# A change to a kernel

A Trainium2 kernel in Tile. Each change is traced through the code before it is run; then its result is given, and at the end why.

## The inputs

From the reference program:

~~~python
D_MODEL = 1024
BATCH = 1
SEQ = 512
DEPTH = 2
HEAD_DIM = 64
SB_HEADS = D_MODEL // HEAD_DIM
SW_Q_HEADS = D_MODEL // HEAD_DIM
SW_KV_HEADS = max(1, SW_Q_HEADS // 8)
SW_GROUP = SW_Q_HEADS // SW_KV_HEADS
SW_IN = (SW_Q_HEADS + 2 * SW_KV_HEADS) * HEAD_DIM
WINDOW = 128
BLOCK = 128
ROPE_THETA = 500000.0
ROT_DIM = HEAD_DIM // 4
D_FF = ((8 * D_MODEL // 3 + 255) // 256) * 256
N_MIXERS = 2
N_SB_LAYERS = (DEPTH + 1) // 2
N_SW_LAYERS = DEPTH // 2
EPS = 1e-6
DEPTH_2 = 1
CHUNK = 64
N_META = 16
N_PAD = CHUNK - N_META
SSD_EXPAND = 2
SSD_D_INNER = SSD_EXPAND * D_MODEL
SSD_HEAD_DIM = 64
SSD_N_HEADS = SSD_D_INNER // SSD_HEAD_DIM
SSD_N_GROUPS = 8
SSD_HEADS_PER_GROUP = SSD_N_HEADS // SSD_N_GROUPS
SSD_D_STATE = 128
SSD_CONV_W = 4
SSD_CONV_DIM = SSD_D_INNER + 2 * SSD_N_GROUPS * SSD_D_STATE
SC_WIDTH = D_MODEL
SC_CONV_W = 3
N_BRANCH = 2
PEER_HEADS = 8
PEER_N_KEYS = 128
PEER_N_EXPERTS = PEER_N_KEYS * PEER_N_KEYS
PEER_D_KEY = 256
PEER_TOPK = 16
def setup_inputs(seed=0):
    out = dict(first_inputs(seed))
    for name, value in second_inputs(seed + 1).items():
        if name != "x":
            out[name + "_2"] = value
    return out
def setup_inputs(seed=0):
    import zlib
    import numpy as np
    out = dict(_drawn_inputs(seed))
    spreads = {}
    factors = {'sw_q_gain': 7.105,
     'sw_k_gain': 7.379,
     'sw_sinks': 45.138,
     'ssd_conv_b_2': 5.909,
     'ssd_d_2': 16.78,
     'ssd_norm_2': 4.543,
     'ln_ffn_2': 3.38}
    for name, (base, spread) in spreads.items():
        noise = np.random.default_rng([zlib.crc32(name.encode()), seed]).standard_normal(out[name].shape)
        drawn = base * np.exp(spread * noise) if base else spread * noise
        out[name] = __import__('jax').numpy.asarray(drawn.astype(out[name].dtype))
    for name, factor in factors.items():
        out[name] = (out[name] * factor).astype(out[name].dtype)
    return out
~~~

## The kernel

This version passes the check below. Parts that the changes do not touch are left out, as marked.

~~~python
import math
from contextlib import ExitStack, contextmanager
import concourse.bass as bass
import numpy as np
import concourse.tile as tile
from concourse import mybir
F32 = mybir.dt.float32
F32R = mybir.dt.float32r
BF = mybir.dt.bfloat16
I32 = mybir.dt.int32
U32 = mybir.dt.uint32
AF = mybir.ActivationFunctionType
# ... lines 13 to 27 left out
class Kernel:
    def __init__(self, tc, ctx, ins, sections):
# ... lines 30 to 34 left out
        self.main = ctx.enter_context(tc.tile_pool(name="main", bufs=1))
        self.wp = ctx.enter_context(tc.tile_pool(name="wp", bufs=1))
        self.chunks = []
        for name, first, n in sections:
            for c in range(n):
                self.chunks.append((name, first + c))
# ... lines 41 to 75 left out
    def conv_chunk(self):
# ... lines 77 to 80 left out
        if i < len(self.chunks):
            while self.n_dma <= min(i + self.RAW - 2, len(self.chunks) - 1):
# ... lines 83 to 89 left out
    def lower(self, i):
        if i in self.raw:
            hi, lo = self.cv[i]
            self.lo_engine.tensor_tensor(lo, self.raw.pop(i), hi.bitcast(F32), op=OP.subtract)
    def convert_ahead(self):
        i = (self.pos - 1) // 8
        while self.n_cv <= min(i + self.CV - 1, len(self.chunks)):
            self.conv_chunk()
    def take(self, name, n=1, ahead=True):
# ... lines 99 to 102 left out
        if o == 0:
            self.cv.pop(i - 2, None)
# ... lines 105 to 116 left out
    def split(self, pool, src, tag, bufs, n=T, lo_engine=None):
# ... lines 118 to 127 left out
    def norm_tile(self, k, squares=True):
# ... lines 129 to 134 left out
        nc.scalar.activation(hi, x, AF.Copy, scale=g)
# ... lines 136 to 150 left out
    def rsqrt_guess(self, ms, n, parts=128):
# ... lines 152 to 155 left out
        nc.scalar.activation(halves(ln, ms), ms, AF.Ln, bias=self.eps[:parts])
        nc.scalar.activation(r0, ln, AF.Exp, scale=-0.5)
        return ln, r0
    def rsqrt_refine(self, pool, ms, n, tag, guess, bufs=1, parts=128):
# ... lines 160 to 166 left out
    def rsqrt(self, pool, ms, n, tag, bufs=1, parts=128):
        return self.rsqrt_refine(pool, ms, n, tag, self.rsqrt_guess(ms, n, parts), bufs, parts)
    def norm_end(self, psum, tag, bufs=None):
# ... lines 170 to 176 left out
    def ffn(self, i, j, ahead, side=iter(()), late=False):
        nc, tc = self.nc, self.tc
        gu, dn = f"gu{i}{j}", f"dn{i}{j}"
        with tc.tile_pool(name=self.name("ffn"), bufs=1, reuse_waits="tile") as sb, \
                tc.tile_pool(name=self.name("ffnp"), bufs=2, space=PSUM, reuse_waits="tile") as ps:
            for half in range(2):
                act = []
                for f in range(FH):
# ... lines 185 to 200 left out
                    act.append(self.split(sb, ru, f"act{f}", 1))
                    next(side, None)
# ... lines 203 to 218 left out
class SB(Kernel):
    def consts(self):
# ... lines 221 to 223 left out
        nc.gpsimd.iota(it, pattern=[[1, 128]], base=0, channel_multiplier=-1, allow_small_or_imprecise_dtypes=True)
# ... lines 225 to 249 left out
    def sb_attention(self, ahead):
        nc, tc = self.nc, self.tc
        mm = nc.tensor.matmul
        with tc.tile_pool(name="sb", bufs=1, reuse_waits="tile") as sb, \
# ... lines 254 to 282 left out
            def vproj(c, banks=None):
                w = []
                def evac(u, p):
                    for e in range(2):
# ... lines 287 to 290 left out
                        nc.scalar.activation(to[:, :, 0::3], src, AF.Copy, scale=r)
# ... lines 292 to 294 left out
                for u in range(2):
                    p = bank("pj") if banks is None else banks[u]
                    for k in range(KD):
                        if u == 0:
                            w.append(self.take("sbv", 2, ahead=k < 4))
# ... lines 300 to 331 left out
            def score(h):
# ... lines 333 to 345 left out
                nc.scalar.activation(a, zz, AF.Abs)
                nc.scalar.activation(a, a, AF.Exp, scale=-1.0)
                nc.scalar.activation(a, a, AF.Ln, bias=1.0)
# ... lines 349 to 450 left out
def blocks(w, order):
    K, M = w.shape
    b = np.asarray(w).reshape(K // 128, 128, M // 128, 128)
    ks = np.array([o[0] for o in order])
    ms = np.array([o[1] for o in order])
    g = b.transpose(0, 2, 1, 3)[ks, ms].reshape(len(order) // 8, 8, 128, 128)
    return np.ascontiguousarray(g.transpose(0, 2, 1, 3)).reshape(len(order) // 8, 128, 1024)
def sb_out_order():
    order, done = [], {}
    for group in SB_OUT.values():
        for d, p0, p1 in group:
            order += [(p, d) for p in range(p0, p1)]
            done[d] = p1
    return order + [(p, d) for d in range(8) for p in range(done.get(d, 0), 8)]
def sb_sections():
    out = [("sbqk", 0, 2), ("sbv", 0, 2), ("sbqk", 2, 1)]
    q = 3
    for n in SB_FILL:
        if n < 16:
            out.append(("sbqk", q, 1))
            q += 1
        else:
            out.append(("sbv", 2 * (n - 16), 2))
# ... lines 474 to 479 left out
SW_SLOT = [("normed", 3), ("scales", -1), ("normed_end", 3), ("rope", 3), ("values", -3), ("fill", 1), ("weights",
           -2), ("out", 0), ("weights", -1), ("score", 0), ("values", -2), ("score", 1), ("scales", 0), ("fill", 0),
# ... lines 482 to 489 left out
def shape_constants():
# ... lines 491 to 504 left out
    at, cols = {}, []
    n = 0
    for name, v in parts.items():
        at[name] = slice(n, n + v.shape[1])
        n += v.shape[1]
        cols.append(v.astype(np.float32))
    return np.ascontiguousarray(np.concatenate(cols, 1)), at
class SW(SB):
    def rope_tables(self, sb):
# ... lines 514 to 529 left out
        for bits in (5, 13, 21, 29):
            c = math.floor(rest * 2 ** bits) / 2.0 ** bits
            cs.append(c)
            rest -= c
        cs.append(rest)
# ... lines 535 to 555 left out
    def sw_attention(self, ahead):
        nc, tc = self.nc, self.tc
        mm = nc.tensor.matmul
        with tc.tile_pool(name="sw", bufs=1, reuse_waits="tile") as sb:
# ... lines 560 to 564 left out
            with tc.tile_pool(name="swps", bufs=1, space=PSUM, reuse_waits="tile") as ps:
# ... lines 566 to 629 left out
                def spread_keys():
                    st["kd"] = []
                    for g in range(2):
# ... lines 633 to 639 left out
                        st["kd"].append((kh, kl))
# ... lines 641 to 647 left out
                def score(h):
# ... lines 649 to 667 left out
                    nc.scalar.activation(es, neg, AF.Exp, bias=sink[:, h:h + 1])
                    for n in range(4):
                        nc.scalar.activation(s[:, n], s[:, n], AF.Exp, bias=neg[:, n:n + 1], accum_out=den[:, n:n + 1])
# ... lines 671 to 680 left out
                def weights(h):
# ... lines 682 to 740 left out
                heads = {"score": score, "scales": scales, "weights": weights, "values": values}
# ... lines 742 to 773 left out
        a, self.at = shape_constants()
# ... lines 775 to 778 left out
def sw_out_order():
    order, done = [], {}
    for group in SW_OUT.values():
        for d, p0, p1 in group:
            order += [(p, d) for p in range(p0, p1)]
            done[d] = p1
    return order + [(p, d) for ds in SW_LAST for d in ds for p in range(done.get(d, 0), 8)]
# ... lines 786 to 825 left out
class Mix(SW):
# ... lines 827 to 832 left out
    def mix(self, ahead):
# ... lines 834 to 836 left out
        with ExitStack() as ctx:
# ... lines 838 to 849 left out
            def project(section, is_wide, evac):
                p = wide()
                for k in range(KD):
# ... lines 853 to 861 left out
                    if k == 3:
                        while late:
                            late.pop(0)()
# ... lines 865 to 879 left out
            with ExitStack() as ssd_ctx:
# ... lines 881 to 884 left out
                nc.gpsimd.iota(it, pattern=[[1, 128]], base=0, channel_multiplier=-1,
# ... lines 886 to 896 left out
                def proj_group(g):
                    G[g] = {}
                    def conv(which, ct, bufs):
                        def evac(p):
# ... lines 901 to 904 left out
                            nc.scalar.activation(c, t[:, 3:], AF.Identity, scale=w[:, 3:4], bias=self.col("convb", ct))
# ... lines 906 to 910 left out
                            late.append(taps)
# ... lines 912 to 936 left out
                def scan(g):
# ... lines 938 to 1018 left out
                    def post(i):
# ... lines 1020 to 1024 left out
                        post_in.append((y, sq))
# ... lines 1026 to 1050 left out
                def normed(g):
# ... lines 1052 to 1057 left out
                    for i in range(2):
# ... lines 1059 to 1063 left out
                        d["y"].append((hi, lo))
# ... lines 1065 to 1073 left out
                while late:
                    late.pop(0)()
# ... lines 1076 to 1080 left out
                for g in range(NG):
                    parts = [proj_group(g + 1) if g + 1 < NG else take_n(sc_gen, 12)]
                    if g:
                        parts.append(out_group(g - 1))
# ... lines 1085 to 1094 left out
            for i in range(3, KD):
                ysc3.append((tile(f"yscH{i}", T, dt=F32R), tile(f"yscL{i}", T, dt=F32R)))
            for _ in sc_gen:
                pass
            while late:
                late.pop(0)()
            self.lo_engine = v
            mg = []
            for d in range(KD):
                gates = []
                for i in range(2):
                    def evac(p):
# ... lines 1107 to 1109 left out
                        gates.append(t)
# ... lines 1111 to 1118 left out
                mg.append(self.split(sb, gates[0], f"mg{d}", 1))
# ... lines 1120 to 1126 left out
    def scan_steps(self, wide, bank, ah, al, dcol, elb, ones1):
        nc, tc = self.nc, self.tc
        mm, v = nc.tensor.matmul, nc.vector
        with tc.tile_pool(name="dts", bufs=1, reuse_waits="tile") as ds:
# ... lines 1131 to 1136 left out
            bias, alog = hp[:, 0:1], hp[:, 1:2]
# ... lines 1138 to 1157 left out
            nc.scalar.activation(a, dt, AF.Abs, bias=bias)
            nc.scalar.activation(a, a, AF.Exp, scale=-1.0)
            nc.scalar.activation(a, a, AF.Ln, bias=1.0)
            nc.scalar.activation(ea, alog, AF.Exp)
            yield
            v.tensor_scalar(ac, dt, bias, 0.0, op0=OP.add, op1=OP.max)
# ... lines 1164 to 1170 left out
            for s, e in zip(STARTS, ENDS):
                nc.scalar.activation(a[:, s:e], ac[:, s:e], AF.Exp, scale=-1.0, bias=ac[:, e - 1:e])
# ... lines 1173 to 1188 left out
    def short_conv(self, project, scaled, late, ysc):
# ... lines 1190 to 1192 left out
        for i in range(KD):
# ... lines 1194 to 1204 left out
            nc.scalar.activation(a, t["c"][:, NM:], AF.Copy, scale=w[:, 2:3])
            v.scalar_tensor_tensor(a, t["c"][:, NM - 1:TM - 1], w[:, 1:2], a, op0=OP.mult, op1=OP.add)
            v.scalar_tensor_tensor(a, t["c"][:, NM - 2:TM - 2], w[:, 0:1], a, op0=OP.mult, op1=OP.add)
            def finish(p):
# ... lines 1209 to 1212 left out
                late.append(lambda: v.tensor_tensor(lo, a, hi.bitcast(F32), op=OP.subtract))
# ... lines 1214 to 1234 left out
def mix_sections():
    out = [("grp", 0, 6)]
    for g in range(8):
        out.append(("grp", 6 * g + 6, 6) if g < 7 else ("sc", 0, 6))
        if g:
            out.append(("so", 2 * (g - 1), 2))
# ... lines 1241 to 1251 left out
NJ = 128
TG = 32
G0 = 128
TD = T - G0
ROWS = 5
NH = 16
class Peer(Mix):
    def peer(self, out):
# ... lines 1260 to 1262 left out
        with ExitStack() as ctx:
            dram = ctx.enter_context(tc.tile_pool(name="spill", bufs=1, space=DRAM))
            sd = [dram.tile([128, TD], F32, name=f"sd{j}", tag=f"sd{j}") for j in range(NJ)]
            gd = dram.tile([TD // TG, 128, NJ, TG], F32, name="gd")
            keep = ctx.enter_context(tc.tile_pool(name="peer", bufs=1, reuse_waits="tile"))
            rcol = keep.tile([128, 8], F32, name="rcolp")
            routed = {t: keep.tile([128, 3, 128], F32, name=f"routed{t}") for t in range(1, 4)}
            iota = keep.tile([128, 128], F32, name="iota")
            nc.gpsimd.iota(iota, pattern=[[1, 128]], base=0, channel_multiplier=0, allow_small_or_imprecise_dtypes=True)
# ... lines 1272 to 1274 left out
            rp = ctx.enter_context(tc.tile_pool(name="rowbuf", bufs=ROWS, reuse_waits="tile"))
# ... lines 1276 to 1278 left out
            ps = actx.enter_context(tc.tile_pool(name="peerps", bufs=2, space=PSUM, reuse_waits="tile"))
# ... lines 1280 to 1304 left out
            def key_scores(m, q):
# ... lines 1306 to 1311 left out
                for t in range(4):
                    waiting.append((sv[t][:, m], si[t][:, m], s[:, t * 128:t * 128 + 128], 128))
            def some_top16(n):
                top16([waiting.pop(0) for _ in range(min(n, len(waiting)))])
            def normalise(k):
# ... lines 1317 to 1319 left out
                nc.scalar.activation(first, first, AF.Copy, scale=self.ngain[:, k:k + 1])
# ... lines 1321 to 1347 left out
            for k in range(KD):
# ... lines 1349 to 1351 left out
                nc.scalar.activation(hi, hn[:, k], AF.Copy, scale=g)
                v.scalar_tensor_tensor(lo, hn[:, k], g, hi.bitcast(F32), op0=OP.mult, op1=OP.subtract)
                xn.append((hi, lo))
            stay, late = {}, {}
            def experts():
                held = []
                def finish(j):
                    if held:
                        if j < NJ - NH:
                            s = sp.tile([128, TD], F32, name=self.name("s"), tag="s")
                        else:
                            s = stay[j] = late["hp"].tile([128, TD], F32, name=f"stay{j}")
                        nc.scalar.activation(s, held.pop(0), AF.Gelu)
                        self.table_now = None
                        if j < NJ - NH:
                            nc.sync.dma_start(sd[j], s)
                for j in range(NJ):
# ... lines 1369 to 1372 left out
                    held.append(p)
                    yield
                finish(NJ - 1)
            def candidates(ts):
                pend = None
                for h in range(8):
                    for i in range(0, len(ts), 2):
                        jobs = []
                        for t in ts[i:i + 2]:
# ... lines 1382 to 1384 left out
                            jobs.append((cs[t][:, h], ci[t][:, h], c.rearrange("p a b -> p (a b)"), 256))
# ... lines 1386 to 1392 left out
            def decode(ts):
                gate, part, found = {}, {}, {}
                def softmax(t):
                    g = gate[t] = gate0 if t == 0 else new("g3")
                    g3 = g.rearrange("p (h k) -> p h k", h=8)
                    v.tensor_tensor(g3, cs[t], cs[t][:, :, 0:1].to_broadcast([128, 8, 16]), op=OP.subtract)
                    self.table("natural_log_exp_and_others")
                    nc.scalar.activation(g, g, AF.Exp, scale=rcol[:, 2 * t:2 * t + 1])
                def normalised(t):
                    g3 = gate[t].rearrange("p (h k) -> p h k", h=8)
                    den = rt.tile([128, 8], F32, name=self.name("den"), tag="den")
                    v.tensor_reduce(den, g3, axis=AX.X, op=OP.add)
                    v.reciprocal(den, den)
                    v.tensor_tensor(g3, g3, den[:, :, None].to_broadcast([128, 8, 16]), op=OP.mult)
                def digits(t, half):
                    c = ci[t].rearrange("p h k -> p (h k)")
                    iu, fl = new("iu", U32), new("fl")
                    if half == 0:
                        v.tensor_scalar(iu, c, 4, None, op0=OP.logical_shift_right)
                    else:
                        v.tensor_scalar(iu, c, 15, None, op0=OP.bitwise_and)
                    v.tensor_copy(fl, iu)
                    sf = rt.tile([128, 8, 16], F32, name=self.name("sf"), tag="sf", bufs=2)
                    v.tensor_copy(sf, si[t][:, half::2])
                    eq = rt.tile([128, 128, 16], F32, name=self.name("eq"), tag="eq", bufs=2)
                    part[t, half] = fl, sf, eq
                def match(t, half, q):
                    fl, sf, eq = part[t, half]
                    r = slice(q * 64, q * 64 + 64)
                    v.tensor_tensor(eq[:, r], fl[:, r, None].to_broadcast([128, 64, 16]),
                                    iota[:, None, :16].to_broadcast([128, 64, 16]), op=OP.is_equal)
                    if t == 0:
                        e = eq[:, r].rearrange("p (h k) i -> p h k i", h=4)
                        v.tensor_tensor(e, e, sf[:, 4 * q:4 * q + 4, None, :].to_broadcast([128, 4, 16, 16]), op=OP.mult)
                        return
                    for h in range(4 * q, 4 * q + 4):
                        e = eq[:, h * 16:h * 16 + 16]
                        nc.gpsimd.tensor_tensor(e, e, sf[:, h, None, :].to_broadcast([128, 16, 16]), op=OP.mult)
                def reduce(t, half):
                    eq = part.pop((t, half))[2]
                    i = found[t, half] = new(f"i{half}")
                    v.tensor_reduce(i, eq, axis=AX.X, op=OP.add)
                items = [(t, half) for t in ts for half in range(2)]
                for n in range(len(items) + 2):
                    if n < len(items):
                        t, half = items[n]
                        digits(t, half)
                        if half == 0:
                            softmax(t)
                        yield 0.8
                        match(t, half, 0)
                        yield 1.3
                    if 1 <= n <= len(items):
                        reduce(*items[n - 1])
                        yield 2.3
                    if n < len(items):
                        match(t, half, 1)
                        yield 1.3
                    if n < len(items) and half == 1:
                        normalised(t)
                        yield 0.6
                    if n >= 2 and items[n - 2][1] == 1:
                        u = items[n - 2][0]
                        transposed(u, [found.pop((u, 0)), found.pop((u, 1)), gate.pop(u)])
                        yield 1.3
                    elif n >= 1 and items[n - 1] == (0, 1):
                        i1, i2 = found.pop((0, 0)), found.pop((0, 1))
                        v.scalar_tensor_tensor(rows, i2, 128.0, i1, op0=OP.mult, op1=OP.add)
                        return
            def transposed(t, srcs):
                p = bank("g")
                for n, src in enumerate(srcs):
                    nc.tensor.transpose(p[:, n * 128:n * 128 + 128], src, self.idf)
                r = routed[t]
                nc.scalar.copy(r, p[:, :384].rearrange("p (a b) -> p a b", a=3))
            def gates():
                route.close()
                late["hp"] = ctx.enter_context(tc.tile_pool(name="stay", bufs=1, reuse_waits="tile"))
                with tc.tile_pool(name="gates", bufs=2, reuse_waits="tile") as gp:
                    stage, stores = {}, []
                    U = {}
                    def hot(n):
# ... lines 1475 to 1482 stand in the diff
                                            op0=OP.is_equal, op1=OP.mult)
                        U[n] = [a, b]
                    def multiply(n):
                        a, b = U[n]
                        p = bank("g").rearrange("p (t j) -> p t j", t=4)
                        for i in range(4):
                            mm(p[:, i], a[:, i], b[:, i], start=i == 0, stop=i == 3)
                        U[n] = p
                    def place(n):
                        o = 4 * n % TG
                        if o == 0:
                            stage["g"] = gp.tile([128, NJ, TG], F32, name=self.name("gs"), tag="gs")
                        g = stage["g"]
                        nc.scalar.copy(g[:, :, o:o + 4].rearrange("p j t -> p t j"), U.pop(n))
                        if o + 4 == TG:
                            for j in range(0, NJ, 32):
                                stores.append((4 * n // TG, j, g))
                    def store():
                        if stores:
                            b, j, g = stores.pop(0)
                            nc.sync.dma_start(gd[b, :, j:j + 32], g[:, j:j + 32])
                    N = TD // 4
                    for n in range(N + 2):
                        for f, lag in ((place, 2), (hot, 0), (multiply, 1)):
                            if 0 <= n - lag < N:
                                f(n - lag)
                        store()
                        yield 1.6
                    while stores:
                        store()
                        yield 0.5
            tables = {0: self.ins["ur"], 1: self.ins["pv"].rearrange("j p c -> (j p) c")}
            flight, issued = [], [0]
            def issue():
                i = issued[0]
                if i >= 256:
                    return
                issued[0] += 1
                r = rp.tile([128, D], F32, name=self.name("row"), tag="row")
                nc.gpsimd.indirect_dma_start(out=r, out_offset=None, in_=tables[i // 128],
                                             in_offset=bass.IndirectOffsetOnAxis(ap=rows[:, i % 128:i % 128 + 1], axis=0))
                flight.append(r)
            def gathered():
                for _ in range(ROWS - 1):
                    issue()
                yield 0
                for i in range(128):
                    r = flight.pop(0)
                    v.tensor_tensor_reduce(r, r, tok["h"], 1.0, 0.0, OP.mult, OP.add, dots[:, i:i + 1])
                    issue()
                    yield 1.4
                nc.scalar.activation(dots, dots, AF.Gelu)
                self.table_now = None
                v.tensor_tensor(dots, dots, gate0, op=OP.mult)
                acc = tok["o"] = tp.tile([128, D], F32, name="toko", tag="tok")
                for i in range(128):
                    r = flight.pop(0)
                    if i == 0:
                        v.tensor_scalar(acc, r, dots[:, :1], None, op0=OP.mult)
                    else:
                        v.scalar_tensor_tensor(acc, r, dots[:, i:i + 1], acc, op0=OP.mult, op1=OP.add)
                    issue()
                    yield 1.4
            def second_phase():
                fin = ctx.enter_context(tc.tile_pool(name="fin", bufs=1, reuse_waits="tile"))
                lnf = late["lnf"] = fin.tile([128, D], F32, name="lnf")
                late["fin"] = fin
                lf = self.ins["ln_final"]
                nc.sync.dma_start(lnf, bass.AP(tensor=lf.tensor, offset=lf.offset, ap=[[0, 128], [1, D]]))
                late["bp"] = self.more = ctx.enter_context(tc.tile_pool(name="phaseb", bufs=4, reuse_waits="tile"))
# ... lines 1553 to 1560 stand in the diff
                        p = bank("g")
                        for k in range(4):
                            nc.tensor.transpose(p[:, k * 128:k * 128 + 128],
                                                self.x[4 * i + k][:, t * 128:t * 128 + 128], self.idf)
                        turned.append(p)
                    for t in range(4):
# ... lines 1567 to 1572 stand in the diff
                yield 1.0
            fetched, ready, weights = [], [], {}
            order = list(range(NJ - NH, NJ)) + list(range(NJ - NH))
            def fetch_gates(n):
                if 8 * n < NJ:
                    j = order[8 * n]
# ... lines 1579 to 1598 stand in the diff
                lo = bp.tile([128, TD], F32R, name=self.name("al"), tag="al", bufs=3)
                nc.scalar.copy(hi, s)
                v.tensor_tensor(lo, s, hi.bitcast(F32), op=OP.subtract)
                ready.append((hi, lo))
                if n % 8 == 7:
                    del weights[n // 8]
                    fetch_gates(n // 8 + 2)
            def routing():
                key_scores(15, last)
                while waiting:
                    some_top16(4)
                    yield 5.7
                yield from candidates([0])
                yield from decode([0])
                state["gather"] = True
                yield from candidates([1, 2, 3])
                self.lo_engine = v
                yield from decode([1, 2, 3])
                yield 1.0
                state["hot"] = True
                yield from gates()
                yield from second_phase()
            def run(side, budget):
                while budget > 0:
                    budget -= next(side, 1e9)
                return budget
            state = {"gather": False, "hot": False}
            side, lines, credit, owed = routing(), gathered(), 0.0, 0.0
# ... lines 1627 to 1633 stand in the diff
                pass
            actx.close()
            ps = ctx.enter_context(tc.tile_pool(name="outps", bufs=1, space=PSUM, reuse_waits="tile"))
            acc = {t: [ps.tile([128, T], F32, name=f"o{t}{i}") for i in range(2)] for t in range(1, 4)}
            fin, lnf = late["fin"], late["lnf"]
            def products(j, t, a, w, i):
                c = slice(t * 128 - G0, t * 128 - G0 + 128)
                self.mm3(acc[t][i], (a[0][:, c], a[1][:, c]), w[i], j == 0, j == NJ - 1)
            def finished(t, parts):
                ms = fin.tile([128, 6], F32, name=self.name("ms"), tag="ms", bufs=2)
                sq = [self.main.tile([128, TM], F32, name=self.name("sqf"), tag=f"xl{2 * t + i}")[:, :T] for i in range(2)]
                for i in range(2):
                    h = self.x[4 * i + t]
                    v.tensor_tensor(h, h, parts[i](), op=OP.add)
                    nc.scalar.activation(sq[i], h, AF.Square, accum_out=ms[:, 4 + i:5 + i])
                v.tensor_scalar(ms[:, 0:1], ms[:, 4:5], ms[:, 5:6], 1.0 / D, op0=OP.add, op1=OP.mult)
                nc.scalar.activation(ms[:, 2:3], ms[:, 0:1], AF.Ln, bias=self.eps)
                nc.scalar.activation(ms[:, 2:3], ms[:, 2:3], AF.Exp, scale=-0.5)
                v.scalar_tensor_tensor(ms[:, 3:4], ms[:, 0:1], EPS, ms[:, 2:3], op0=OP.add, op1=OP.mult)
                v.scalar_tensor_tensor(ms[:, 3:4], ms[:, 3:4], -0.5, ms[:, 2:3], op0=OP.mult, op1=OP.mult)
                v.scalar_tensor_tensor(ms[:, 3:4], ms[:, 3:4], 1.5, ms[:, 2:3], op0=OP.add, op1=OP.mult)
                for i in range(2):
                    c = slice(i * 512, i * 512 + 512)
                    v.scalar_tensor_tensor(sq[i], self.x[4 * i + t], ms[:, 3:4], lnf[:, c], op0=OP.mult, op1=OP.mult)
                    nc.sync.dma_start(out[t * 128:t * 128 + 128, c], sq[i])
            END = NJ - 3
            left = None
            for j in range(END):
                self.lo_engine = v
                a = ready.pop(0)
                w = [self.take("pv", 4) for _ in range(2)]
                for t in range(1, 4):
                    for i in range(2):
                        products(j, t, a, w, i)
                fetch(j + 6)
                prepare(j + 2)
                owed = run(lines, owed + 1.5)
            for _ in lines:
                pass
            prepare(NJ - 1)
            last = [(j, ready.pop(0), [self.take("pv", 4) for _ in range(2)]) for j in range(END, NJ)]
            self.table("natural_log_exp_and_others")
            finished(0, [lambda i=i: tok["o"][:, i * 512:i * 512 + 512] for i in range(2)])
            for t in range(1, 4):
                def closed(i):
                    for j, a, w in last:
                        products(j, t, a, w, i)
                    return acc[t][i]
                finished(t, [lambda i=i: closed(i) for i in range(2)])
def pack_peer(w_q, keys, u, vv):
    wq = blocks(w_q, [(k, m) for m in range(16) for k in range(8)])
    kt = np.ascontiguousarray(np.asarray(keys).reshape(16, 128, 128).transpose(2, 0, 1))
    u = np.asarray(u).reshape(128, 128, 8, 128)
    pu = np.ascontiguousarray(u.transpose(1, 3, 2, 0)).reshape(128, 128, 1024)
    ur = np.ascontiguousarray(u.transpose(1, 0, 2, 3)).reshape(16384, 1024)
    pv = np.ascontiguousarray(np.asarray(vv).reshape(128, 128, 1024).transpose(1, 0, 2))
    return wq, kt, pu, ur, pv
PEER_SECTIONS = [("wq", 0, 16), ("pu", 0, 128), ("pv", 128 - NH, NH), ("pv", 0, 128 - NH)]
def shapes_and_order():
    order = [("gu00", 0, 22), ("dn00", 0, 11), ("gu00", 22, 22), ("dn00", 11, 11)]
    order += sb_sections()
    for n in ("01", "10"):
        order += [("gu" + n, 0, 22), ("dn" + n, 0, 11), ("gu" + n, 22, 22), ("dn" + n, 11, 11)]
    order += [("sw", 0, 10), ("swo", 0, 8), ("gu11", 0, 22), ("dn11", 0, 11), ("gu11", 22, 22), ("dn11", 11, 11)]
    return order + mix_sections() + PEER_SECTIONS
def body(tc, ins, out):
    with ExitStack() as ctx:
        ctx.enter_context(tc.manual_schedule())
        k = Peer(tc, ctx, ins, shapes_and_order())
        nc = tc.nc
        k.load_cols()
        gains = [k.col("gains", 8 * i, 8) for i in range(6)]
        def then(gain, wide=False):
            def ahead(i):
                if i == 0:
                    k.norm_begin(gain, wide)
                k.norm_tile(i)
            return ahead
        k.norm_begin(gains[0])
        k.dma_chunk()
# ... lines 1714 to 1766 left out
~~~

## The check

Each version is built for the chip and then run in the instruction-level simulator with its race detector on. The run must end, and the outputs must be finite and agree with the reference within bounds. A version can fail by a data race, a semaphore race, a deadlock, NaN or inf, wrong values, a read of memory that it has not written, or a refusal by the build. The simulator fills memory that was never written with NaN and refuses most reads of bytes that still belong to an earlier tile. Tile gives a tile its slot at its first write; tiles of one tag take their slots in the order in which the code first writes them, while other ready work may be reordered; a deadlock over slots is found when the kernel is built.

## Change 1, to the kernel above

~~~diff
--- before.py
+++ after.py
@@ -1475,8 +1475,10 @@
                         t0 = G0 + 4 * n
                         r, o = routed[t0 // 128], t0 % 128
                         a = gp.tile([128, 4, 128], F32, name=self.name("oh1"), tag="oh1", bufs=3)
-                        for i in range(4):
+                        for i in range(3):
                             nc.gpsimd.tensor_scalar(a[:, i], iota, r[:, 0, o + i:o + i + 1], None, op0=OP.is_equal)
+                        nc.scalar.activation(a[:, 3], iota, AF.Abs, bias=r[:, 0, o + 3:o + 4], scale=-1.0)
+                        nc.scalar.activation(a[:, 3], a[:, 3], AF.Relu, bias=1.0, scale=-1.0)
                         b = gp.tile([128, 4, 128], F32, name=self.name("oh2"), tag="oh2", bufs=3)
                         for i in range(4):
                             v.tensor_scalar(b[:, i], iota, r[:, 1, o + i:o + i + 1], r[:, 2, o + i:o + i + 1],
@@ -1553,8 +1555,6 @@
                 self.RAW = 6
                 for n in range(2):
                     fetch_gates(n)
-                for n in range(6):
-                    fetch(n)
                 for i in range(2):
                     turned = []
                     for t in range(4):
@@ -1567,6 +1567,8 @@
                         nc.scalar.copy(self.x[4 * i + t], turned[t])
                     yield 0.5
                 yield 1.0
+                while len(stay) < 2:
+                    yield 2.0
                 prepare(0)
                 yield 1.0
                 prepare(1)
@@ -1579,20 +1581,15 @@
                     g = weights[n] = late["bp"].tile([128, TD // TG, 8, TG], F32, name=self.name("g"), tag="g", bufs=2)
                     nc.sync.dma_start(g, gd[:, :, j:j + 8].rearrange("b p j t -> p b j t"))
             def fetch(n):
-                if n >= NJ:
-                    return
-                j = order[n]
-                if j in stay:
-                    s = stay[j]
-                else:
+                if NH <= n < NJ:
                     s = self.main.tile([128, TM], F32, name=self.name("s"), tag=f"xh{n % KD}")[:, :TD]
-                    nc.sync.dma_start(s, sd[j])
-                fetched.append(s)
+                    nc.sync.dma_start(s, sd[order[n]])
+                    fetched.append(s)
             def prepare(n):
                 if n >= NJ:
                     return
                 bp = late["bp"]
-                s, g = fetched.pop(0), weights[n // 8][:, :, n % 8]
+                s, g = stay.pop(order[n]) if n < NH else fetched.pop(0), weights[n // 8][:, :, n % 8]
                 by = s.rearrange("p (a b) -> p a b", b=TG)
                 v.tensor_tensor(by, by, g, op=OP.mult)
                 hi = bp.tile([128, TD], F32R, name=self.name("ah"), tag="ah", bufs=3)
@@ -1627,7 +1624,7 @@
             for _ in experts():
                 if state["gather"]:
                     owed = run(lines, owed + (1.9 if state["hot"] else 1.3))
-                    credit = run(side, credit + (1.95 if state["hot"] else 2.6))
+                    credit = run(side, credit + (2.1 if state["hot"] else 2.9))
                 else:
                     credit = run(side, credit + 4.2)
             for _ in side:
~~~

### Trace

1. The diff, in order:
 - `hot`: the fourth one-hot column `a[:, 3]` of tag `oh1` moves from one GpSimd op to two ScalarE activations (Abs, then Relu in place), with bias `r[:, 0, o + 3:o + 4]`.
 - `second_phase`: the six `fetch(n)` calls go.
 - `second_phase`: `while len(stay) < 2: yield 2.0` comes before `prepare(0)`.
 - `fetch`: acts only for `NH <= n < NJ`, always into tag `xh{n % KD}`.
 - `prepare`: for `n < NH` takes `stay.pop(order[n])`.
 - Pacing: 1.95 becomes 2.1 and 2.6 becomes 2.9, so the side generator runs further ahead of the experts.

2. Value of the new column. The first activation gives `|r - iota|`, from scale -1.0 and a per-partition bias. The second gives `relu(1 - |r - iota|)`. `r` holds a key index: `reduce` sums an equality mask times integer indices, and the result is transposed. For r = 5 the columns 4, 5, 6 give distances 1, 0, 1 and results 0, 1, 0. Column 127 gives 122, then relu(-121) = 0. Integers below 128 are exact in fp32, and the old `is_equal` needed the same exactness. Equal to the old column.

3. Legality. Input `iota` and `a` are F32 in SBUF, and the bias is a [128,1] column. With n = 0, t0 = 128, r = `routed[1]`, o = 0, bias column 3. With n = 31, t0 = 252, o = 124, column 127, the last. With n = 95, t0 = 508, `routed[3]`, column 127 again. An immediate bias of 1.0 is also used in `nc.scalar.activation(a, a, AF.Ln, bias=1.0)`. Abs and Relu: the Trainium skill's page on ScalarE activation LUTs says relu and abs are in every set as filler, so Gelu's set holds them. Legal.

4. Does the added ScalarE work close a cycle over `oh1` (3 slots)? The loop order is `place(n-2)`, `hot(n)`, `multiply(n-1)`. At n = 3, `hot(3)` needs the slot of `a` from n = 0, whose last reader `multiply(0)` was written on trip 1. `place(0)` was written on trip 2. Thus the ScalarE instruction in `hot(3)` waits for its slot on PE work that is earlier in program order; `multiply(0)` waits on GpSimd, ScalarE and VectorE parts of `hot(0)`. A middle trip, n = 50, waits on `multiply(47)`, written on trip 48. On n = 96 and 97 `hot` is out of range and only the tail of `multiply` and `place` runs. Each edge points backwards; no cycle.

5. Ordering inside `a`. GpSimd writes 0..2 and ScalarE writes 3, with an in-place read on ScalarE, then `mm(p[:, i], a[:, i], b[:, i], ...)` reads. All are tile accesses outside any critical section, so semaphores are derived for them, the ScalarE-to-ScalarE dependency included. All four columns are written before `multiply`.

6. Who fills `stay`? `finish(j)` sets `stay[j]` for j from `NJ - NH` = 112 to 127, in order. `order[0]` = 112 and `order[1]` = 113. When the wait ends with two entries, they are 112 and 113, just what `prepare(0)` and `prepare(1)` pop. The Gelu that writes the tile is emitted in the same call to `finish`, with no yield between, so the bytes have a writer.

7. Can the wait spin for ever? During experts, `run` deducts 2.0 per yield and stops at a nonpositive budget. After experts, `for _ in side` resumes it, but `experts` has then ended with `finish(NJ - 1)`, so all sixteen entries exist. If nothing was popped, len is 16. It ends on every pacing.

8. `finish(112)` needs `late["hp"]`, set at the start of `gates`. Larger credits bring `gates` earlier, never later, so this key is not put at risk.

9. Main loop by hand. j = 0: `fetch(6)` does nothing, `prepare(2)` pops 114. j = 10: `fetch(16)` loads `sd[0]` into `xh0`; `prepare(12)` pops 124. j = 13: `prepare(15)` pops 127, the last. j = 14: `fetch(20)`, then `prepare(16)` takes the first entry of `fetched`, n = 16. j = 121: `fetch(127)`. j = 124: `fetch(130)` does nothing, `prepare(126)`. Then `prepare(127)`. The list order agrees throughout, and 112 fetched tiles meet 112 pops. At j = 14, n = 16..20 are outstanding over eight tags, so `xh0` is rewritten for n = 24 at j = 18, after `prepare(16)` was written at j = 14. No slot cycle.

10. `sd` rows 0..111 are all stored in `experts`, which ends before the main loop; DRAM tiles are tracked. The old code would have read a never-written `sd[112]` had `second_phase` started too early; the new wait stands in for that timing.

11. Does an earlier `second_phase` collide with running experts? It reads `gd` after `while stores` has emitted all stores. It transposes `self.x` in place, four transposes before four copies in one step, while experts work on `xn`; the expert matmuls at 1369 to 1372 are left out. It keeps four `g` banks at once. `bank` is left out, so whether the expert bank shares that tag cannot be seen. `gates` already runs `g` banks amid experts; the passing code may have reached this point only after them. It remains a residual risk.

12. Space. The new code adds no tag. `phaseb`, `fin`, `stay` and the pools of `actx` coexist in both versions, since `actx.close()` follows the side loop. Raising `self.RAW` to 6 earlier only widens prefetch; the tag choice for raw chunks is left out. `prepare(0)` and `prepare(1)` use two of three `ah` slots, and `prepare(2)` the third before the first is reused by `prepare(3)` at j = 1, after the products of j = 0 are written.

13. Weighing. Values, keys, list order and slot order close on printed lines. The riskiest new access is `stay.pop(order[n])` in `second_phase` while experts still run, closed by `while len(stay) < 2`. What is left is the hidden bank and chunk tags under earlier interleaving. The forecast is that the version meets the check.

Verdict before the run: it passes the check (chance of passing: 80 in 100).

### Result

The version passed the check. It also gave the right result on a Trainium2 chip.

## Why change 1 passed

A near version deadlocked:

~~~text
DeadlockException: Deadlock detected!
Tile s_2929_28948 (needed by I-28949, InstDMACopy from kernel.py::1591) is waiting for a slot of tag 'xh2' of pool 'main' (bufs=1); all of that tag's slots are held by xh_2133_22159.
Tile s_2952_29139 (needed by I-29146, InstMatmult from kernel.py::114) is waiting for a slot of tag 's' of pool 'peerps' (bufs=2); all of that tag's slots are held by s_2947_29058, s_2950_29101.
Tile row_2954_29178 (needed by I-29181, InstDMACopy from kernel.py::1524) is waiting for a slot of tag 'row' of pool 'rowbuf' (bufs=5); all of that tag's slots are held by row_2942_29044, row_2948_29092, row_2949_29097, row_2951_29135, row_2953_29173.
[cut]
~~~

From that version to this one:

~~~diff
--- before.py
+++ after.py
@@ -1556,6 +1556,4 @@
                 for n in range(2):
                     fetch_gates(n)
-                for n in range(6):
-                    fetch(n)
                 for i in range(2):
                     turned = []
@@ -1570,4 +1568,6 @@
                     yield 0.5
                 yield 1.0
+                while len(stay) < 2:
+                    yield 2.0
                 prepare(0)
                 yield 1.0
@@ -1582,18 +1582,13 @@
                     nc.sync.dma_start(g, gd[:, :, j:j + 8].rearrange("b p j t -> p b j t"))
             def fetch(n):
-                if n >= NJ:
-                    return
-                j = order[n]
-                if j in stay:
-                    s = stay[j]
-                else:
+                if NH <= n < NJ:
                     s = self.main.tile([128, TM], F32, name=self.name("s"), tag=f"xh{n % KD}")[:, :TD]
-                    nc.sync.dma_start(s, sd[j])
-                fetched.append(s)
+                    nc.sync.dma_start(s, sd[order[n]])
+                    fetched.append(s)
             def prepare(n):
                 if n >= NJ:
                     return
                 bp = late["bp"]
-                s, g = fetched.pop(0), weights[n // 8][:, :, n % 8]
+                s, g = stay.pop(order[n]) if n < NH else fetched.pop(0), weights[n // 8][:, :, n % 8]
                 by = s.rearrange("p (a b) -> p a b", b=TG)
                 v.tensor_tensor(by, by, g, op=OP.mult)
~~~

The weak point is `tag=f"xh{n % KD}"` in `fetch`: `main` has `bufs=1`, so a slot frees only after its previous holder's last reader.

In the near version `second_phase` called `fetch(n)` for six n while experts were still being written. For n = 2 the index is 114. Because 114 was not yet in `stay`, the else branch made a new tile. The message shows this: `s_2929_28948` wants `xh2`, held by `xh_2133_22159`, likely a hi half of the normalised input that later expert products read. An `InstMatmult` meanwhile waits for a `peerps` slot of tag `s`. The first and second waits likely close the cycle together with queue order; the full chain is cut. Had it built, `sd[114]` would have been read though `finish` stores only `j < NJ - NH` (not run).

Here `if NH <= n < NJ:` keeps `xh` untouched until `fetch(16)` at j = 10 of the main loop, after all experts are written. The first sixteen come from `stay.pop(order[n])`, and `while len(stay) < 2` ensures 112 and 113 exist before `prepare(0)` and `prepare(1)`.

The deciding rule is the checker's: with `bufs=1`, a tile gets its slot at first write, once the holder is released.

The trace in hindsight. Steps 6, 7 and 9 decided it: `stay` entries exist before their pops, the loop ends, and `xh` is first fetched at n = 16. Step 10 saw the hazard of an early `second_phase`, but only as an unwritten `sd[112]`; it missed the `xh` slot still held for experts, which is how the near version failed. Step 9 checked reuse among fetched tiles, never the tags' earlier holders.

Step 11 is false: "four transposes before four copies". The loops over t and k give 16 transposes before four copies for each i.

Step 11's doubt about `bank` and step 12's about raw chunk tags rested on left-out lines; the pass settles them for this build.

To carry over. When pacing moves a generator's phase earlier, check each branch that tests whether a producer has already run, and who still holds the single slot its fallback tile would take.
